# A change to a kernel

A Trainium2 kernel in raw Bass for eight cores. Each change is traced through the code before it is run; then its result is given, and at the end why.

## The inputs

From the reference program:

~~~python
D_MODEL = 1024
BATCH = 8
SEQ = 2048
DEPTH = 1
D_MIX = D_MODEL
FOX_HEADS = 8
FOX_HEAD_DIM = 64
FOX_WIDTH = FOX_HEADS * FOX_HEAD_DIM
MLSTM_HEADS = 4
MLSTM_HEAD_DIM = 128
MLSTM_WIDTH = MLSTM_HEADS * MLSTM_HEAD_DIM
MLSTM_CONV = 4
MLSTM_CHUNK = 64
Q_BLOCK = 128
IN_COLS = 3 * FOX_WIDTH + FOX_HEADS + 3 * MLSTM_WIDTH + 2 * MLSTM_HEADS + MLSTM_WIDTH
D_FF = 2816
FFN_CONV = 3
N_MOD = 6
EPS = 1e-6
def setup_inputs(seed: int = 0) -> dict:
    key = jax.random.key(seed)
    ks = jax.random.split(key, 24)
    f32 = jnp.float32
    nrm = lambda k, shape: jax.random.normal(k, shape, f32)
    x = nrm(ks[0], (BATCH, SEQ, D_MODEL))
    c = nrm(ks[1], (BATCH, D_MODEL))
    w_ada = nrm(ks[2], (DEPTH, D_MODEL, N_MOD * D_MODEL)) * (0.5 * D_MODEL ** -0.5)
    b_ada = 0.02 * nrm(ks[3], (DEPTH, N_MOD * D_MODEL))
    g_pre_mix = 1.0 + 0.05 * nrm(ks[4], (DEPTH, D_MODEL))
    g_post_mix = 1.0 + 0.05 * nrm(ks[5], (DEPTH, D_MODEL))
    w_in = nrm(ks[6], (DEPTH, D_MODEL, IN_COLS)) * D_MODEL ** -0.5
    b_gate = jnp.concatenate([
        3.0 + 0.5 * nrm(ks[7], (DEPTH, FOX_HEADS)),
        0.1 * nrm(ks[8], (DEPTH, MLSTM_HEADS)),
        3.0 + 0.5 * nrm(ks[9], (DEPTH, MLSTM_HEADS))],
        axis=-1)
    mlstm_conv_w = nrm(ks[10], (DEPTH, MLSTM_CONV, 2 * MLSTM_WIDTH)) * MLSTM_CONV ** -0.5
    mlstm_conv_b = 0.02 * nrm(ks[11], (DEPTH, 2 * MLSTM_WIDTH))
    g_mlstm_head = 1.0 + 0.05 * nrm(ks[12], (DEPTH, MLSTM_WIDTH))
    w_out = nrm(ks[13], (DEPTH, D_MIX, D_MODEL)) * D_MIX ** -0.5
    g_pre_ffn = 1.0 + 0.05 * nrm(ks[14], (DEPTH, D_MODEL))
    g_post_ffn = 1.0 + 0.05 * nrm(ks[15], (DEPTH, D_MODEL))
    w_up = nrm(ks[16], (DEPTH, D_MODEL, 2 * D_FF)) * D_MODEL ** -0.5
    ffn_conv_w = nrm(ks[17], (DEPTH, FFN_CONV, 2 * D_FF)) * FFN_CONV ** -0.5
    ffn_conv_b = 0.02 * nrm(ks[18], (DEPTH, 2 * D_FF))
    w_down = nrm(ks[19], (DEPTH, D_FF, D_MODEL)) * D_FF ** -0.5
    return {"x": x, "c": c, "w_ada": w_ada, "b_ada": b_ada, "g_pre_mix": g_pre_mix,
            "g_post_mix": g_post_mix, "w_in": w_in, "b_gate": b_gate, "mlstm_conv_w": mlstm_conv_w,
            "mlstm_conv_b": mlstm_conv_b, "g_mlstm_head": g_mlstm_head, "w_out": w_out,
            "g_pre_ffn": g_pre_ffn, "g_post_ffn": g_post_ffn, "w_up": w_up, "ffn_conv_w": ffn_conv_w,
            "ffn_conv_b": ffn_conv_b, "w_down": w_down}
~~~

## The kernel

This version passes the check below. Parts that the changes do not touch are left out, as marked.

~~~python
import math
from contextlib import ExitStack
import numpy as np
import concourse.bass as bass
import concourse.mybir as mybir
from concourse.bass_utils import run_bass_kernel_spmd
F32 = mybir.dt.float32
BF16 = mybir.dt.bfloat16
AF = mybir.ActivationFunctionType
ALU = mybir.AluOpType
NCORES = 8
SEQ = 2048
DM = 1024
DFF = 2816
EPS = 1e-6
# ... lines 16 to 22 left out
C_MCW = 88
C_MCB = 120
C_GMH = 128
C_FCW = 132
# ... lines 27 to 29 left out
def build_nc(debug_taps=False):
# ... lines 31 to 37 left out
    d_wout = nc.dram_tensor("wout", [8 * 128, 1024], F32, kind="ExternalInput").ap()
# ... lines 39 to 49 left out
    with ExitStack() as st:
        def sem(name):
            return st.enter_context(nc.semaphore(name))
        def sbt(stack, name, F, dt):
            return stack.enter_context(nc.sbuf_tensor("sb_" + name, [128, F], dt))
        def AP(t, F, off, dims, p0=0, npart=128):
            return bass.AP(t, p0 * F + off, [[F, npart]] + [list(d) for d in dims])
        PSALL = st.enter_context(nc.psum_tensor("ps", [128, 4096], F32))
        PS = [PSALL[:, i * 512:(i + 1) * 512] for i in range(8)]
# ... lines 59 to 67 left out
        AR = sbt(st, "AR", 8 * 2048, BF16)
# ... lines 69 to 73 left out
        ident_b = cb[:, 0:128]
# ... lines 75 to 114 left out
        with ExitStack() as phB:
# ... lines 116 to 131 left out
            with ExitStack() as ph:
# ... lines 133 to 156 left out
                s_vps = sem("pe_v")
# ... lines 158 to 231 left out
                def pe_proj(blk, s):
                    bank = pe_bank(12 * blk + s)
                    if s < 8:
# ... lines 235 to 237 left out
                        for kc in range(8):
                            if s == 0:
                                pe.wait_ge(s_h, 8 * blk + kc + 1)
                            i = pe.matmul(bank, W[ch][:, kc * 128:(kc + 1) * 128], hblk(kc, blk),
                                          start=(kc == 0), stop=(kc == 7))
                        i.then_inc(s_kps if s % 2 == 0 else s_qps, 1)
                    else:
# ... lines 245 to 247 left out
                        for kc in range(8):
                            i = pe.matmul(bank, BIGA[:, kc * 2048 + tt * 128: kc * 2048 + (tt + 1) * 128],
# ... lines 250 to 260 left out
                def pe_f():
# ... lines 262 to 288 left out
                    for idx in range(len(items) + LA):
                        if idx < len(items):
# ... lines 291 to 300 left out
                            if diag:
                                i = pe.matmul(PS[idx % 4][:, 0:128], ident_b, trineg_b, start=False, stop=True)
# ... lines 303 to 321 left out
                def act_square(blk):
# ... lines 323 to 325 left out
                    act.activation(SQ[:, 0:4096], XB[blk % 2], AF.Square).then_inc(s_sq, 1)
                def act_rstd(blk):
# ... lines 328 to 332 left out
                    act.activation(RSTD[:, 0:512], RSTD[:, 0:512], AF.Exp, scale=-0.5).then_inc(s_rstd, 1)
                def act_q(blk, ch):
                    bank = PS[(12 * blk + 2 * ch + 1) % 4]
                    act.wait_ge(s_qps, 4 * blk + ch + 1)
                    for hh in range(2):
                        hq = 2 * ch + hh
                        act.activation(QZ[hh * 64:(hh + 1) * 64, hq * 2048 + blk * 512: hq * 2048 + (blk + 1) * 512],
                                       bank[hh * 64:(hh + 1) * 64, :], AF.Identity, scale=0.125).then_inc(s_qz, 1)
                def act_f():
# ... lines 342 to 347 left out
                    for blk in range(4):
                        if blk < 3:
                            act_square(blk + 1)
                        else:
                            act.wait_ge(s_g, 2)
                            act.activation(SPc[:, 0:256], GX[:, 0:256], AF.Exp, scale=-1.0).then_inc(s_ga, 1)
# ... lines 354 to 360 left out
                        for tt in range(blk * 4, blk * 4 + 4):
                            act.wait_ge(s_vps, tt + 1)
                            act.activation(AP(VA, 16384, tt * 1024, [[256, 4], [1, 64]]),
                                           AP(PSALL, 4096, (tt % 4) * 512, [[128, 4], [1, 64]]), AF.Copy).then_inc(s_va, 1)
# ... lines 365 to 372 left out
                def dve_xn(blk, c):
                    dve.wait_ge(s_rstd, blk + 1)
                    xs = XB[blk % 2][:, c * 512:(c + 1) * 512]
                    dve.tensor_tensor(xs, xs, RSTD[:, 0:512], ALU.mult).then_inc(s_xn, 1)
                def dve_h(blk, c):
                    dve.wait_ge(s_xn, blk * 8 + c + 1)
                    dve.tensor_scalar(hblk(c, blk), XB[blk % 2][:, c * 512:(c + 1) * 512], der[:, c:c + 1], modT[:, c:c + 1],
                                      ALU.mult, ALU.add).then_inc(s_h, 1)
# ... lines 381 to 389 left out
                def dve_vcopy(tt):
                    dve.wait_ge(s_va, tt + 1)
                    dve.tensor_copy(AP(VA, 16384, tt * 1024 + 128 + 64, [[256, 4], [1, 64]]),
                                    AP(PSALL, 4096, (tt % 4) * 512 + 64, [[128, 4], [1, 64]])).then_inc(s_vd, 1)
                def dve_gates1():
# ... lines 395 to 397 left out
                    dve.tensor_tensor(AP(GX, 256, 0, [[16, 16], [1, 16]]), AP(GT, 256, 0, [[16, 16], [1, 16]]),
                                      AP(smalls, NSM, C_BG, [[0, 16], [1, 16]]), ALU.add).then_inc(s_g, 1)
                    dve.memset(OFFS[:, 0:16], 0.0).then_inc(s_g, 1)
                def dve_gates2():
                    dve.wait_ge(s_gcum, 1)
                    for j in range(16):
                        dve.wait_ge(s_g, 3 + j)
                        dve.tensor_tensor(OFFS[:, (j + 1) * 16:(j + 2) * 16], PS[7][:, j * 16:(j + 1) * 16],
                                          OFFS[:, j * 16:(j + 1) * 16], ALU.add).then_inc(s_g, 1)
                    dve.wait_ge(s_g, 19)
                    dve.tensor_tensor(AP(MID, 128, 0, [[16, 8], [1, 16]]), AP(OFFS, 272, 0, [[32, 8], [1, 16]]),
                                      AP(OFFS, 272, 32, [[32, 8], [1, 16]]), ALU.add).then_inc(s_g, 1)
                    dve.tensor_tensor(CS[:, 0:256], PS[6][:, 0:256], OFFS[:, 0:256], ALU.add).then_inc(s_g, 1)
                    dve.wait_ge(s_g, 20)
                    dve.tensor_scalar(MID[:, 0:128], MID[:, 0:128], 0.5, None, ALU.mult).then_inc(s_g, 1)
                def dve_gates3():
                    dve.wait_ge(s_g, 22)
                    for j in range(16):
                        dve.tensor_tensor(AP(BIASF, 1024, j * 64, [[8, 8], [1, 8]]),
                                          AP(CS, 256, j * 16, [[0, 8], [1, 8]]),
                                          AP(MID, 128, 0, [[16, 8], [1, 8]]), ALU.subtract).then_inc(s_g, 1)
                def dve_gates4():
                    dve.tensor_tensor(AP(AI, 64, 0, [[4, 16], [1, 4]]), AP(CS, 256, 12, [[16, 16], [1, 4]]),
                                      AP(GX, 256, 8, [[16, 16], [1, 4]]), ALU.add).then_inc(s_g, 1)
                def dve_f():
                    dve.wait_ge(s_small, 16)
                    for s in range(16):
# ... lines 425 to 429 left out
                        if s == 8:
                            dve.wait_ge(s_mod, 8)
                            dve.scalar_tensor_tensor(der[:, 0:8], modT[:, 8:16], 1.0, smalls[:, C_GPM:C_GPM + 8],
                                                     ALU.add, ALU.mult).then_inc(s_der, 1)
# ... lines 434 to 464 left out
                    for idx in range(len(items) + LA):
                        if idx >= LA:
                            h, qb, j = items[idx - LA]
                            c, p0, rd, bn = h // 2, (h % 2) * 64, qb % 2, h * 8 + qb
                            if j == 2 * qb + 1:
# ... lines 470 to 473 left out
                                dve.tensor_tensor(OT[p0:p0 + 64, c * 2048 + qb * 256: c * 2048 + (qb + 1) * 256],
                                                  PS[4 + rd][p0:p0 + 64, 0:256], RD[rd][p0:p0 + 64, 0:256],
                                                  ALU.mult).then_inc(s_on, 1)
# ... lines 477 to 479 left out
                    dve.tensor_tensor(der[:, 8:16], modT[:, 16:24], smalls[:, C_GOM:C_GOM + 8], ALU.mult).then_inc(s_der2, 1)
                    dve.scalar_tensor_tensor(der[:, 16:24], modT[:, 32:40], 1.0, smalls[:, C_GPF:C_GPF + 8],
                                             ALU.add, ALU.mult).then_inc(s_der2, 1)
                    dve.tensor_tensor(der[:, 24:32], modT[:, 40:48], smalls[:, C_GOF:C_GOF + 8], ALU.mult).then_inc(s_der2, 1)
# ... lines 484 to 489 left out
            WOR = sbt(phB, "WOR", 8192, BF16)
            WO = WOR
            WORF = WOR[:].bitcast(F32)
            s_wo = [sem(f"dma_wo{m}") for m in range(8)]
# ... lines 494 to 496 left out
            with ExitStack() as ph:
                QKm = AR
                ACM = [WORF[:, i * 1024:(i + 1) * 1024] for i in range(3)]
                SIG = [WORF[:, 3072 + i * 512: 3584 + i * 512] for i in range(2)]
                TAILS = sbt(ph, "tails", 8 * 3, F32)
                GMB = sbt(ph, "gmb", 512, F32)
                GP = sbt(ph, "GP", 8 * 512, BF16)
                V = [sbt(ph, f"Vm{i}", 516, BF16) for i in range(3)]
                WK = [sbt(ph, f"WK{i}", 512, F32) for i in range(2)]
# ... lines 506 to 512 stand in the diff
                CB = [sbt(ph, f"CBm{i}", 516, BF16) for i in range(2)]
                A0 = sbt(ph, "A0", 129, F32)
                RWP = [sbt(ph, f"RWP{i}", 100, F32) for i in range(2)]
                RW = RWP[0][:, 32:100]
                MB = sbt(ph, "MB", 68, F32)
                GARG = sbt(ph, "GARG", 256, F32)
# ... lines 519 to 524 stand in the diff
                s_gmb = sem("dma_gmb")
                s_macc = sem("act_mconv")
                s_mtap = sem("dve_mtaps")
                s_qk = sem("act_qk")
                s_mops = sem("pe_o_tile")
                s_sig = sem("act_tanh_o")
                s_sg = sem("pool_sigmoid")
# ... lines 532 to 535 left out
                s_wk = sem("pool_wk")
                s_sp = sem("pe_s")
                s_p = sem("dve_pm")
                s_ktp = sem("pe_kt")
                s_kt = sem("act_kt")
                s_mvp = sem("pe_v_tile")
                s_mv = sem("act_v")
                s_vw = sem("pool_vw")
                s_pv = sem("pe_pv")
                s_dl = sem("pe_delta")
                s_cd = sem("pool_cdec")
                s_ct = sem("dve_ct")
# ... lines 548 to 553 stand in the diff
                s_ym = sem("dve_ym")
                s_ytp = sem("pe_yt")
                s_ot = sem("act_ot")
                def tapcum(n):
                    return 3 * min(n, 8) + 6 * max(0, n - 8)
                def bc4(t, F, c, inner):
# ... lines 560 to 571 stand in the diff
                    pool.memset(CT[:], 0.0).then_inc(s_cinit, 1)
                    pool.memset(CB[1][:], 0.0).then_inc(s_cinit, 1)
                    pool.memset(kcol[:, 3:4], math.log(EPS)).then_inc(s_cinit, 1)
                    for i in range(2):
                        pool.memset(RWP[i][0:1, 0:36], 0.0).then_inc(s_cinit, 1)
                    for i in range(3):
                        pool.memset(AP(V[i], 516, 128, [[129, 4], [1, 1]]), 1.0).then_inc(s_cinit, 1)
                    for half in range(2):
                        for i in range(8):
                            n = half * 8 + i
# ... lines 582 to 587 left out
                            pool.tensor_scalar(sg, sg, 0.5, 0.5, ALU.mult, ALU.add).then_inc(s_sg, 1)
                            pool.wait_ge(s_sg, n + 1)
                            if half == 1:
                                pool.wait_ge(s_ym, 4 * (i + 1))
                            pool.tensor_tensor(GP[:, i * 512:(i + 1) * 512], sg, GMB[:], ALU.mult).then_inc(s_gp, 1)
                        if half == 0:
                            pool.wait_ge(s_gca, 4)
                            pool.wait_ge(s_cinit, 8)
# ... lines 596 to 619 stand in the diff
                    pool.tensor_tensor(h4(WK[c % 2][:]), AP(cf, 512, 128, [[0, 4], [1, 128]]), bc4(GE, 256, WG + c * 4, 128),
                                       ALU.mult).then_inc(s_wk, 1)
                def sp_m():
                    sp.dma_start(out=GMB[:], in_=bass.AP(d_gmh, 0, [[0, 128], [1, 512]])).then_inc(s_gmb, 16)
                    for v, (src, c0) in enumerate([(der, 8), (der, 16), (modT, 24), (der, 24)]):
                        sp.dma_start(out=bass.AP(d_bc, v * 1024, [[1, 128], [128, 8]]), in_=src[:, c0:c0 + 8],
                                     allow_slow_non_contiguous=True).then_inc(s_bcw, 16)
                    sp.wait_ge(s_bcw, 64)
                    for v in range(4):
                        sp.dma_start(out=BC[v][:], in_=bass.AP(d_bc, v * 1024, [[0, 128], [1, 1024]])).then_inc(s_bc, 16)
                def pe_qk(n):
                    half, p = n // 8, n % 2
# ... lines 632 to 634 left out
                    if n == 8:
                        pe.wait_ge(s_mv, 8)
                        pe.wait_ge(s_p, 8)
                    if n == 9:
                        pe.wait_ge(s_kt, 8)
                        pe.wait_ge(s_ot, 8)
                    for b2 in range(2):
                        for kc in range(8):
                            i = pe.matmul(PS[2 * p + b2], WM[n % 4][:, kc * 128:(kc + 1) * 128], hblk(kc, 2 * half + b2),
                                          start=(kc == 0), stop=(kc == 7))
                    i.then_inc(s_mps, 1)
                def pe_o(t):
# ... lines 647 to 650 left out
                    if t == 8:
                        pe.wait_ge(s_ym, 4 * 8)
# ... lines 653 to 656 left out
                def pe_v(t):
                    if t:
                        pe.wait_ge(s_mv, t)
                    for kc in range(8):
                        i = pe.matmul(PS[0], BIGA[:, kc * 2048 + t * 128: kc * 2048 + (t + 1) * 128],
                                      WTM[:, kc * 1024: kc * 1024 + 512], start=(kc == 0), stop=(kc == 7))
                    i.then_inc(s_mvp, 1)
                def pe_yt(c):
                    pe.wait_ge(s_ym, 4 * (c + 1))
                    if c:
                        pe.wait_ge(s_ot, c)
                    for h in range(4):
                        i = pe.matmul(PS[3].bitcast(BF16)[:, h * 128:(h + 1) * 128], Y[c % 2][:, h * 128:(h + 1) * 128], ident_b,
                                      is_transpose=True)
                    i.then_inc(s_ytp, 1)
                def pe_m():
                    for half in range(2):
                        c0 = half * 8
                        for i8 in range(8):
                            pe_qk(c0 + i8)
                            if half == 1 and i8 == 0:
                                pe_yt(7)
                            if half == 0 or i8 >= 1:
                                pe_o(c0 + i8 - (1 if half else 0))
                            if half == 0 and i8 == 0:
                                pe.matmul(PS[7][0:64, 0:128], AI[:, 0:64], ident_f, is_transpose=True).then_inc(s_gcp, 1)
                            if half == 0 and i8 == 2:
# ... lines 684 to 686 left out
                            if half == 0 and i8 == 4:
                                pe.wait_ge(s_gcd, 7)
                                pe.matmul(PS[7][:, 192:260], ones_f[0:1, :], RW[0:1, 0:68], start=True, stop=True).then_inc(s_gcp, 1)
                        if half == 1:
                            pe_o(15)
                        pe.wait_ge(s_qk, 8 * (half + 1))
                        pe.wait_ge(s_sig, 8 * (half + 1))
# ... lines 694 to 744 stand in the diff
                    if n >= 3:
                        act.wait_ge(s_qk, n - 2)
                    if n < 8:
                        act.activation(TAILS[:, ch * 3:(ch + 1) * 3], PSALL[:, 1024 * p + 1021: 1024 * p + 1024], AF.Copy)
                    act.activation(ACM[n % 3], PSALL[:, 1024 * p: 1024 * (p + 1)], AF.Identity,
                                   bias=smalls[:, C_MCB + ch: C_MCB + ch + 1],
                                   scale=smalls[:, C_MCW + ch * 4 + 3: C_MCW + ch * 4 + 4]).then_inc(s_macc, 1)
                def act_silu(n):
                    half, ch = n // 8, n % 8
                    act.wait_ge(s_mtap, tapcum(n + 1))
                    act.activation(QKm[:, ch * 2048 + half * 1024: ch * 2048 + (half + 1) * 1024], ACM[n % 3],
                                   AF.Silu).then_inc(s_qk, 1)
                def act_tanh(t):
# ... lines 758 to 760 left out
                    act.activation(SIG[t % 2], PS[4 + t % 2], AF.Tanh, scale=0.5).then_inc(s_sig, 1)
                def act_v(c):
                    act.wait_ge(s_mvp, c + 1)
                    if c >= 3:
                        act.wait_ge(s_dl, c - 2)
                    act.activation(AP(V[c % 3], 516, 0, [[129, 4], [1, 128]]), h4(PS[0]), AF.Copy).then_inc(s_mv, 1)
                def act_cb(c):
                    act.wait_ge(s_ct, c + 1)
                    act.activation(CB[c % 2][:], CT[:], AF.Copy).then_inc(s_cb2, 1)
                def act_sq(c):
# ... lines 771 to 777 stand in the diff
                    act.wait_ge(s_rr, 2 * c + 1)
                    act.activation(RR[:, c * 4:(c + 1) * 4], RR[:, c * 4:(c + 1) * 4], AF.Exp, scale=-0.5).then_inc(s_rr, 1)
                def act_ot(c):
                    act.wait_ge(s_ytp, c + 1)
                    act.activation(AP(OT, 16384, 4 * 2048 + c * 128, [[2048, 4], [1, 128]]),
                                   h4(PS[3].bitcast(BF16)[:, 0:512]), AF.Copy).then_inc(s_ot, 1)
                def act_m():
                    for half in range(2):
                        c0 = half * 8
                        for i8 in range(8):
                            act_conv(c0 + i8)
                            if half == 1 and i8 == 0:
                                act_ot(7)
                            if half == 0 or i8 >= 1:
                                act_tanh(c0 + i8 - (1 if half else 0))
                            if i8:
                                act_silu(c0 + i8 - 1)
                        if half == 1:
                            act_tanh(15)
                        act_silu(c0 + 7)
                        if half == 0:
                            act.wait_ge(s_gcd, 13)
                            act.activation(GE[:, 0:64], GARG[:, 0:64], AF.Exp, bias=kcol[:, 1:2]).then_inc(s_gca, 1)
                            act.activation(GE[:, 64:128], GARG[:, 64:128], AF.Exp).then_inc(s_gca, 1)
# ... lines 802 to 826 stand in the diff
                    acc, base = ACM[n % 3], 1024 * p
                    for k in range(1, 4):
                        wcol = smalls[:, C_MCW + ch * 4 + 3 - k: C_MCW + ch * 4 + 4 - k]
                        if k > 1:
                            dve.wait_ge(s_mtap, tapcum(n) + (k - 1) * (2 if half else 1))
                        dve.scalar_tensor_tensor(acc[:, k:1024], PSALL[:, base: base + 1024 - k], wcol, acc[:, k:1024],
                                                 ALU.mult, ALU.add).then_inc(s_mtap, 1)
                        if half:
                            dve.scalar_tensor_tensor(acc[:, 0:k], TAILS[:, ch * 3 + 3 - k: ch * 3 + 3], wcol, acc[:, 0:k],
                                                     ALU.mult, ALU.add).then_inc(s_mtap, 1)
                def dve_g_a():
# ... lines 838 to 840 left out
                    dve.tensor_reduce(A0[0:64, 128:129], A0[0:64, 0:128], mybir.AxisListType.X, ALU.max).then_inc(s_gcd, 1)
                def dve_g_b():
                    dve.wait_ge(s_gcp, 2)
                    dve.wait_ge(s_cinit, 8)
# ... lines 845 to 850 left out
                def dve_g_c():
                    dve.wait_ge(s_gcp, 3)
                    dve.tensor_copy(MB[:], PS[7][:, 192:260]).then_inc(s_gcd, 1)
                    dve.wait_ge(s_gcd, 8)
                    dve.tensor_tensor(GARG[:, 0:64], AI[:, 0:64], MB[:, 4:68], ALU.subtract).then_inc(s_gcd, 1)
                    dve.tensor_tensor(GARG[:, 64:128], MB[:, 0:64], MB[:, 4:68], ALU.subtract).then_inc(s_gcd, 1)
                    dve.tensor_tensor(GARG[:, 128:192].rearrange("p (c h) -> p c h", h=4),
                                      AP(CS, 256, 12, [[16, 16], [1, 4]]), AP(MB, 68, 4, [[4, 16], [1, 4]]),
                                      ALU.subtract).then_inc(s_gcd, 1)
# ... lines 860 to 887 stand in the diff
                def dve_m():
                    for half in range(2):
                        c0 = half * 8
                        for i8 in range(8):
                            dve_taps(c0 + i8)
                            if half == 0:
                                if i8 == 0:
                                    dve_g_a()
                                if i8 == 2:
# ... lines 897 to 913 stand in the diff
                pe_m()
                act_m()
                dve_m()
                end_stage()
            ARF = AR[:].bitcast(F32)
            W = [AR[:, i * 1024:(i + 1) * 1024] for i in range(4)]
# ... lines 920 to 929 left out
            with ExitStack() as ph:
# ... lines 931 to 954 left out
                def pool_c():
# ... lines 956 to 958 left out
                    for t in range(0, 16, 2):
# ... lines 960 to 962 left out
                        pool.tensor_tensor(HB[t % 3][:], H0[t % 2][:], BC[2][:], ALU.add).then_inc(s_hbp, 1)
# ... lines 964 to 976 left out
                def pe_htrans(t):
# ... lines 978 to 983 left out
                    for c in range(8):
                        ii = pe.matmul(PS[6 + t % 2].bitcast(BF16)[:, c * 128:(c + 1) * 128], HB[t % 3][:, c * 128:(c + 1) * 128],
                                       ident_b, is_transpose=True)
                    ii.then_inc(s_tp, 1)
                def pe_c():
                    for t in range(16 + 3):
                        if t < 16:
                            if t >= 3:
                                pe.wait_ge(s_xm, t - 2)
                            for kc in range(8):
                                if t == 0:
                                    pe.wait_ge(s_wo[kc], 16)
                                for hf in range(2):
                                    ii = pe.matmul(PS[2 * (t % 3) + hf], OT[:, kc * 2048 + t * 128: kc * 2048 + (t + 1) * 128],
                                                   WO[:, kc * 1024 + hf * 512: kc * 1024 + (hf + 1) * 512],
# ... lines 999 to 1002 left out
                def act_c():
                    for t in range(16 + 3):
                        if t < 16:
                            act.wait_ge(s_ops, t + 1)
                            act.activation(JK[:], PSALL[:, 1024 * (t % 3): 1024 * (t % 3 + 1)], AF.Square, scale=1.0 / 32,
# ... lines 1008 to 1011 left out
                            act.activation(SS[:, 32 + t: 33 + t], SS[:, 32 + t: 33 + t], AF.Exp, scale=-0.5).then_inc(s_rs1, 1)
                        if 1 <= t < 17:
                            act.wait_ge(s_x1, t)
                            act.activation(JK[:], X1[(t - 1) % 3][:], AF.Square, scale=1.0 / 32,
# ... lines 1016 to 1019 left out
                            act.activation(SS[:, 47 + t: 48 + t], SS[:, 47 + t: 48 + t], AF.Exp, scale=-0.5).then_inc(s_rs2, 1)
                        if t >= 3:
                            act.wait_ge(s_tp, t - 2)
                            act.activation(AP(BIGA, 16384, (t - 3) * 128, [[2048, 8], [1, 128]]),
                                           PS[6 + (t - 3) % 2].bitcast(BF16), AF.Copy).then_inc(s_ht, 1)
                def dve_c():
                    for t in range(16 + 1):
                        if t < 16:
# ... lines 1028 to 1032 left out
                            dve.scalar_tensor_tensor(X1[t % 3][:], PSALL[:, 1024 * (t % 3): 1024 * (t % 3 + 1)],
                                                     SS[:, 32 + t: 33 + t], BC[0][:], ALU.mult, ALU.mult).then_inc(s_xm, 1)
                            dve.wait_ge(s_xm, t + 1)
                            dve.wait_ge(s_xt[t % 4], 16 * (t // 4 + 1))
                            dve.tensor_tensor(X1[t % 3][:], X1[t % 3][:], XT[t % 4][:], ALU.add).then_inc(s_x1, 1)
                        if t >= 1:
# ... lines 1039 to 1042 left out
                            dve.scalar_tensor_tensor(H0[u % 2][:], X1[u % 3][:], SS[:, 48 + u: 49 + u], BC[1][:], ALU.mult,
                                                     ALU.mult).then_inc(s_h0, 1)
                            if u % 2 == 1:
# ... lines 1046 to 1048 left out
                                dve.tensor_tensor(HB[u % 3][:], H0[u % 2][:], BC[2][:], ALU.add).then_inc(s_hbd, 1)
# ... lines 1050 to 1054 left out
        with ExitStack() as ph:
# ... lines 1056 to 1058 left out
            with ExitStack() as ph2:
# ... lines 1060 to 1063 left out
                def pool_u():
# ... lines 1065 to 1070 left out
                    for i in range(22):
# ... lines 1072 to 1080 left out
                        pool.tensor_tensor(G[:, i * 2048:(i + 1) * 2048], ACC[(2 * i) % 3][:, 0:2048],
                                           ACC[(2 * i + 1) % 3][:, 0:2048], ALU.mult).then_inc(s_gg, 1)
# ... lines 1083 to 1095 left out
                def act_acc(w, hf):
# ... lines 1097 to 1100 left out
                    act.activation(ACC[w % 3][:, hf * 1024:(hf + 1) * 1024], PSALL[:, o + hf * 1024: o + (hf + 1) * 1024],
                                   AF.Identity, bias=smalls[:, C_FCB + ch: C_FCB + ch + 1],
                                   scale=smalls[:, C_FCW + ch * 3 + 2: C_FCW + ch * 3 + 3]).then_inc(s_acc, 1)
# ... lines 1104 to 1112 left out
                def dve_u():
                    for w in range(44):
                        ch, o = up_chunk(w), 2048 * (w % 2)
                        for hf in range(2):
                            dve.wait_ge(s_acc, 2 * w + hf + 1)
                            for tap in (1, 0):
# ... lines 1119 to 1122 left out
                                dve.scalar_tensor_tensor(
                                    ACC[w % 3][:, lo:hi], PSALL[:, o + lo - sh: o + hi - sh],
                                    smalls[:, C_FCW + ch * 3 + tap: C_FCW + ch * 3 + tap + 1], ACC[w % 3][:, lo:hi],
                                    ALU.mult, ALU.add).then_inc(s_tap, 1)
# ... lines 1127 to 1130 left out
            with ExitStack() as ph2:
                BIGF = BIGA[:].bitcast(F32)
                XT = [BIGF[:, i * 1024:(i + 1) * 1024] for i in range(3)]
                Y = [BIGF[:, (3 + i) * 1024:(4 + i) * 1024] for i in range(2)]
# ... lines 1135 to 1144 left out
                def sp_store(t):
                    sp.wait_ge(s_xo, t + 1)
                    sp.dma_start(out=d_out[t * 128:(t + 1) * 128, :], in_=Y[t % 2]).then_inc(s_out[t % 2], 16)
# ... lines 1148 to 1263 left out
~~~

## The check

Each version is built for the chip and then run in the instruction-level simulator with its race detector on. The run must end, and the outputs must be finite and agree with the reference within bounds. A version can fail by a data race, a semaphore race, a deadlock, NaN or inf, wrong values, a read of memory that it has not written, or a refusal by the build. The simulator fills memory that was never written with NaN and refuses most reads of bytes that still belong to an earlier tile. The race detector takes semaphore waits and drains, with what follows from them, as order. Queue order serves between TensorE's matmuls and transposes, except in the row-tile case below; on another engine it does not order a compute instruction's write after an earlier compute instruction's read, whatever the distance. It also counts as data races, when nothing orders them, two engines on one PSUM bank and 32-partition quadrant, reads included; two matmuls from different row tiles of one tiling mode into one bank and quadrant; and two Pool instructions in which different Q7 cores both read or both write the same 16 partitions, the cores being counted from each operand's start partition. A wait on an engine's compute instruction covers its earlier compute instructions. Most reads of SBUF or PSUM bytes last written under another tensor's name are refused, padding included.

## Change 1, to the kernel above

~~~diff
--- before.py
+++ after.py
@@ -506,7 +506,7 @@
                 P = [sbt(ph, f"Pm{i}", 512, BF16) for i in range(2)]
                 KT = [sbt(ph, f"KT{i}", 512, BF16) for i in range(2)]
                 VW = [sbt(ph, f"VW{i}", 516, BF16) for i in range(2)]
-                SQ4 = [sbt(ph, f"SQ4_{i}", 516, F32) for i in range(2)]
+                SQ4 = [sbt(ph, f"SQ4_{i}", 512, F32) for i in range(2)]
                 Y = [sbt(ph, f"Ym{i}", 512, BF16) for i in range(2)]
                 CT = sbt(ph, "CT", 516, F32)
                 CD = sbt(ph, "CDm", 516, F32)
@@ -519,6 +519,7 @@
                 GE = sbt(ph, "GE", 256, F32)
                 SSQ = sbt(ph, "SSQ", 64, F32)
                 E2 = sbt(ph, "E2m", 64, F32)
+                DN = sbt(ph, "DNm", 4, F32)
                 RR = sbt(ph, "RRm", 64, F32)
                 WG, DECAY, FLOOR, WGN = 0, 64, 128, 192
                 s_cinit = sem("pool_c_init")
@@ -548,6 +549,7 @@
                 s_cb2 = sem("act_cb")
                 s_sqm = sem("act_sqm")
                 s_ssq = sem("dve_ssq")
+                s_dn = sem("dve_den")
                 s_e2 = sem("dve_e2")
                 s_tt = sem("dve_tt")
                 s_rr = sem("act_rr")
@@ -560,12 +562,13 @@
                     return AP(t, F, c, [[1, 4], [0, inner]])
                 def h129(ap):
                     return ap.rearrange("p (h l) -> p h l", h=4)
-                def num_ap(off, n):
-                    return AP(PSALL, 4096, 4 * 512 + off, [[512, 2], [129, 2], [1, n]])
-                def pairs(ap, n):
-                    return ap.rearrange("p (b h l) -> p b h l", b=2, h=2)[:, :, :, 0:n]
-                def hcol(bank, h):
-                    return PS[bank + h // 2][:, (h % 2) * 129:(h % 2) * 129 + 129]
+                def ncol(c, h):
+                    return PS[4 + c % 2][:, h * 128:(h + 1) * 128]
+                def dcol(h):
+                    return PS[6 + h // 2][:, (h % 2) * 129:(h % 2) * 129 + 129]
+                DEN = PS[6][:, 384:388]
+                def h22(ap):
+                    return ap.rearrange("p (b h l) -> p b h l", b=2, h=2)
                 def h4(ap):
                     return ap.rearrange("p (h l) -> p h l", h=4)
                 def pool_m():
@@ -596,24 +599,32 @@
                         else:
                             pool.wait_ge(s_qk, 16)
                             pool.wait_ge(s_gp, 16)
-                            for m in range(8):
-                                pool.dma_start(out=WO[:, m * 1024:(m + 1) * 1024],
-                                               in_=d_wout[m * 128:(m + 1) * 128, :]).then_inc(s_wo[m], 16)
-                        for c in range(half * 8, half * 8 + 8):
-                            if c == 0:
-                                pool_wk(0)
-                            if c < 15:
-                                pool_wk(c + 1)
-                                if c:
-                                    pool.wait_ge(s_ct, c)
-                                    pool.wait_ge(s_cb2, c)
-                                pool.tensor_tensor(h129(CD[:]), h129(CT[:]), bc4(GE, 256, DECAY + (c + 1) * 4, 129),
-                                                   ALU.mult).then_inc(s_cd, 1)
-                                pool.wait_ge(s_mv, c + 1)
-                                if c >= 2:
-                                    pool.wait_ge(s_dl, c - 1)
-                                pool.tensor_tensor(h129(VW[c % 2][:]), h129(V[c % 3][:]), bc4(GE, 256, WGN + c * 4, 129),
-                                                   ALU.mult).then_inc(s_vw, 1)
+                        c0 = half * 8
+                        pool_wk(c0)
+                        pool_vw(c0)
+                        pool_cd(c0)
+                        pool_wk(c0 + 1)
+                        for c in range(c0, c0 + 8):
+                            if c + 1 < min(15, c0 + 8):
+                                pool_vw(c + 1)
+                                pool_cd(c + 1)
+                            if c + 2 < c0 + 8:
+                                pool_wk(c + 2)
+                            if half == 1 and c - c0 < 4:
+                                for m in range(2 * (c - c0), 2 * (c - c0) + 2):
+                                    pool.dma_start(out=WO[:, m * 1024:(m + 1) * 1024],
+                                                   in_=d_wout[m * 128:(m + 1) * 128, :]).then_inc(s_wo[m], 16)
+                def pool_cd(c):
+                    if c:
+                        pool.wait_ge(s_ct, c)
+                    pool.tensor_tensor(h129(CD[:]), h129(CT[:]), bc4(GE, 256, DECAY + (c + 1) * 4, 129),
+                                       ALU.mult).then_inc(s_cd, 1)
+                def pool_vw(c):
+                    pool.wait_ge(s_mv, c + 1)
+                    if c >= 2:
+                        pool.wait_ge(s_dl, c - 1)
+                    pool.tensor_tensor(h129(VW[c % 2][:]), h129(V[c % 3][:]), bc4(GE, 256, WGN + c * 4, 129),
+                                       ALU.mult).then_inc(s_vw, 1)
                 def pool_wk(c):
                     if c >= 2:
                         pool.wait_ge(s_p, c - 1)
@@ -694,51 +705,62 @@
                         if half == 0:
                             pe.wait_ge(s_gcd, 13)
                         pe_v(c0)
+                        pe_s(c0)
+                        pe_kt(c0)
+                        pe_v(c0 + 1)
                         for c in range(c0, c0 + 8):
-                            if c:
-                                pe.wait_ge(s_p, c)
-                            for h in range(4):
-                                i = pe.matmul(PS[1][:, h * 128:(h + 1) * 128],
-                                              QKm[:, (4 + h) * 2048 + c * 128: (4 + h) * 2048 + (c + 1) * 128],
-                                              QKm[:, h * 2048 + c * 128: h * 2048 + (c + 1) * 128], start=True, stop=True)
-                            i.then_inc(s_sp, 1)
-                            if c:
-                                pe.wait_ge(s_kt, c)
-                            for h in range(4):
-                                i = pe.matmul(PS[2].bitcast(BF16)[:, h * 128:(h + 1) * 128],
-                                              QKm[:, (4 + h) * 2048 + c * 128: (4 + h) * 2048 + (c + 1) * 128], ident_b,
-                                              is_transpose=True)
-                            i.then_inc(s_ktp, 1)
-                            if c + 1 < c0 + 8:
-                                pe_v(c + 1)
                             pe.wait_ge(s_p, c + 1)
                             pe.wait_ge(s_mv, c + 1)
+                            if c >= 2:
+                                pe.wait_ge(s_ym, 4 * (c - 1))
                             if c:
-                                pe.wait_ge(s_ym, 4 * c)
+                                pe.wait_ge(s_ct, c)
+                                pe.wait_ge(s_dn, c)
+                                pe.wait_ge(s_cb2, c)
+                            else:
+                                pe.wait_ge(s_cinit, 8)
                             for h in range(4):
-                                pe.matmul(hcol(4, h), P[c % 2][:, h * 128:(h + 1) * 128], V[c % 3][:, h * 129:(h + 1) * 129],
-                                          start=True, stop=False, skip_group_check=True)
-                                if h == 0:
-                                    if c:
-                                        pe.wait_ge(s_cb2, c)
-                                    else:
-                                        pe.wait_ge(s_cinit, 8)
-                                i = pe.matmul(hcol(4, h), QKm[:, h * 2048 + c * 128: h * 2048 + (c + 1) * 128],
-                                              CB[(c + 1) % 2][:, h * 129:(h + 1) * 129], start=False, stop=True,
+                                p_h, q_h = P[c % 2][:, h * 128:(h + 1) * 128], QKm[:, h * 2048 + c * 128: h * 2048 + (c + 1) * 128]
+                                v_h, c_h = V[c % 3][:, h * 129:(h + 1) * 129], CB[(c + 1) % 2][:, h * 129:(h + 1) * 129]
+                                pe.matmul(ncol(c, h), p_h, v_h[:, 0:128], start=True, stop=False, skip_group_check=True)
+                                pe.matmul(DEN[:, h:h + 1], p_h, v_h[:, 128:129], start=True, stop=False, skip_group_check=True)
+                                pe.matmul(ncol(c, h), q_h, c_h[:, 0:128], start=False, stop=True, skip_group_check=True)
+                                i = pe.matmul(DEN[:, h:h + 1], q_h, c_h[:, 128:129], start=False, stop=True,
                                               skip_group_check=True)
                             i.then_inc(s_pv, 1)
                             if c < 15:
                                 pe.wait_ge(s_kt, c + 1)
                                 pe.wait_ge(s_vw, c + 1)
-                                if c:
-                                    pe.wait_ge(s_ct, c)
                                 for h in range(4):
-                                    i = pe.matmul(hcol(6, h), KT[c % 2][:, h * 128:(h + 1) * 128],
-                                                  VW[c % 2][:, h * 129:(h + 1) * 129], start=True, stop=True)
+                                    i = pe.matmul(dcol(h), KT[c % 2][:, h * 128:(h + 1) * 128],
+                                                  VW[c % 2][:, h * 129:(h + 1) * 129], start=True, stop=True,
+                                                  skip_group_check=True)
                                 i.then_inc(s_dl, 1)
-                            if c > c0:
-                                pe_yt(c - 1)
+                            if c + 1 < c0 + 8:
+                                pe_s(c + 1)
+                                pe_kt(c + 1)
+                            if c - 2 >= c0:
+                                pe_yt(c - 2)
+                            if c + 2 < c0 + 8:
+                                pe_v(c + 2)
+                        pe_yt(c0 + 6)
                     pe_yt(15)
+                def pe_s(c):
+                    if c:
+                        pe.wait_ge(s_p, c)
+                    for h in range(4):
+                        i = pe.matmul(PS[1][:, h * 128:(h + 1) * 128],
+                                      QKm[:, (4 + h) * 2048 + c * 128: (4 + h) * 2048 + (c + 1) * 128],
+                                      QKm[:, h * 2048 + c * 128: h * 2048 + (c + 1) * 128], start=True, stop=True)
+                    i.then_inc(s_sp, 1)
+                def pe_kt(c):
+                    if c:
+                        pe.wait_ge(s_kt, c)
+                    for h in range(4):
+                        i = pe.matmul(PS[2].bitcast(BF16)[:, h * 128:(h + 1) * 128],
+                                      QKm[:, (4 + h) * 2048 + c * 128: (4 + h) * 2048 + (c + 1) * 128], ident_b,
+                                      is_transpose=True)
+                    i.then_inc(s_ktp, 1)
                 def act_conv(n):
                     p, ch = n % 2, n % 8
                     act.wait_ge(s_mps, n + 1)
@@ -771,7 +793,7 @@
                     act.wait_ge(s_pv, c + 1)
                     if c >= 2:
                         act.wait_ge(s_tt, c - 1)
-                    act.activation(pairs(SQ4[c % 2][:], 129), num_ap(0, 129), AF.Square, scale=128.0 ** -0.5).then_inc(s_sqm, 1)
+                    act.activation(SQ4[c % 2][:], PS[4 + c % 2], AF.Square, scale=128.0 ** -0.5).then_inc(s_sqm, 1)
                 def act_r(c):
                     act.wait_ge(s_tt, c + 1)
                     act.activation(RR[:, c * 4:(c + 1) * 4], RR[:, c * 4:(c + 1) * 4], AF.Ln).then_inc(s_rr, 1)
@@ -802,25 +824,28 @@
                             act.activation(GE[:, 128:192], GARG[:, 128:192], AF.Exp, bias=kcol[:, 3:4], scale=2.0).then_inc(s_gca, 1)
                             act.activation(GE[:, 192:252], GARG[:, 192:252], AF.Exp, bias=kcol[:, 1:2]).then_inc(s_gca, 1)
                         act_v(c0)
+                        act_kt(c0)
+                        act_v(c0 + 1)
                         for c in range(c0, c0 + 8):
                             if c > c0:
-                                act_cb(c - 1)
-                            act.wait_ge(s_ktp, c + 1)
-                            if c >= 2:
-                                act.wait_ge(s_dl, c - 1)
-                            act.activation(KT[c % 2][:], PS[2].bitcast(BF16)[:, 0:512], AF.Copy).then_inc(s_kt, 1)
-                            if c > c0:
                                 act_r(c - 1)
+                            act_sq(c)
+                            if c < 15:
+                                act_cb(c)
                             if c + 1 < c0 + 8:
-                                act_v(c + 1)
-                            if c >= c0 + 2:
+                                act_kt(c + 1)
+                            if c - 2 >= c0:
                                 act_ot(c - 2)
-                            act_sq(c)
-                        if half == 0:
-                            act_cb(c0 + 7)
+                            if c + 2 < c0 + 8:
+                                act_v(c + 2)
                         act_r(c0 + 7)
                         act_ot(c0 + 6)
                     act_ot(15)
+                def act_kt(c):
+                    act.wait_ge(s_ktp, c + 1)
+                    if c >= 2:
+                        act.wait_ge(s_dl, c - 1)
+                    act.activation(KT[c % 2][:], PS[2].bitcast(BF16)[:, 0:512], AF.Copy).then_inc(s_kt, 1)
                 def dve_taps(n):
                     half, p, ch = n // 8, n % 2, n % 8
                     dve.wait_ge(s_macc, n + 1)
@@ -860,28 +885,42 @@
                     dve.wait_ge(s_gcd, 11)
                     dve.tensor_scalar(GARG[:, 128:192], GARG[:, 128:192], 50.0, None, ALU.min).then_inc(s_gcd, 1)
                     dve.tensor_tensor(GARG[:, 192:252], AI[:, 0:60], MB[:, 8:68], ALU.subtract).then_inc(s_gcd, 1)
+                def dve_den(c):
+                    dve.wait_ge(s_pv, c + 1)
+                    if c >= 2:
+                        dve.wait_ge(s_rr, 2 * (c - 1))
+                    dve.tensor_copy(DN[:], DEN).then_inc(s_dn, 1)
                 def dve_norm_m(c):
                     c4 = slice(c * 4, (c + 1) * 4)
-                    sq = h129(SQ4[c % 2][:])
+                    dve.wait_ge(s_dn, c + 1)
+                    dve.scalar_tensor_tensor(E2[:, c4], DN[:], EPS, DN[:], ALU.mult, ALU.mult).then_inc(s_e2, 1)
+                    dve.wait_ge(s_e2, 2 * c + 1)
+                    dve.tensor_tensor(E2[:, c4], E2[:, c4], GE[:, FLOOR + c * 4: FLOOR + c * 4 + 4], ALU.max).then_inc(s_e2, 1)
                     dve.wait_ge(s_sqm, c + 1)
-                    dve.tensor_reduce(SSQ[:, c4], sq[:, :, 0:128], mybir.AxisListType.X, ALU.add).then_inc(s_ssq, 1)
-                    dve.scalar_tensor_tensor(E2[:, c4], AP(SQ4[c % 2], 516, 128, [[129, 4]]), 128.0 * EPS,
-                                             GE[:, FLOOR + c * 4: FLOOR + c * 4 + 4], ALU.mult, ALU.max).then_inc(s_e2, 1)
+                    dve.tensor_reduce(SSQ[:, c4], h4(SQ4[c % 2][:]), mybir.AxisListType.X, ALU.add).then_inc(s_ssq, 1)
                     dve.wait_ge(s_ssq, c + 1)
-                    dve.wait_ge(s_e2, c + 1)
+                    dve.wait_ge(s_e2, 2 * (c + 1))
                     dve.tensor_tensor(RR[:, c4], SSQ[:, c4], E2[:, c4], ALU.add).then_inc(s_tt, 1)
                 def dve_state(c):
                     dve.wait_ge(s_dl, c + 1)
                     dve.wait_ge(s_cd, c + 1)
-                    dve.tensor_tensor(CT[:].rearrange("p (b l) -> p b l", b=2), CD[:].rearrange("p (b l) -> p b l", b=2),
-                                      AP(PSALL, 4096, 6 * 512, [[512, 2], [1, 258]]), ALU.add).then_inc(s_ct, 1)
+                    if c:
+                        dve.wait_ge(s_cb2, c)
+                    dve.tensor_tensor(h22(CT[:]), h22(CD[:]), AP(PSALL, 4096, 6 * 512, [[512, 2], [129, 2], [1, 129]]),
+                                      ALU.add).then_inc(s_ct, 1)
+                def dve_p(c):
+                    dve.wait_ge(s_sp, c + 1)
+                    dve.wait_ge(s_wk, c + 1)
+                    if c >= 2:
+                        dve.wait_ge(s_pv, c - 1)
+                    dve.tensor_tensor(P[c % 2][:], PS[1], WK[c % 2][:], ALU.mult).then_inc(s_p, 1)
                 def dve_y(c):
                     dve.wait_ge(s_rr, 2 * (c + 1))
                     dve.wait_ge(s_gp, 8 * (c // 8 + 1))
                     if c >= 2:
                         dve.wait_ge(s_ytp, c - 1)
                     for h in range(4):
-                        dve.scalar_tensor_tensor(Y[c % 2][:, h * 128:(h + 1) * 128], hcol(4, h)[:, 0:128],
+                        dve.scalar_tensor_tensor(Y[c % 2][:, h * 128:(h + 1) * 128], ncol(c, h),
                                                  RR[:, c * 4 + h: c * 4 + h + 1],
                                                  GP[:, (c % 8) * 512 + h * 128: (c % 8) * 512 + (h + 1) * 128],
                                                  ALU.mult, ALU.mult).then_inc(s_ym, 1)
@@ -897,17 +936,16 @@
                                     dve_g_b()
                                 if i8 == 4:
                                     dve_g_c()
+                        dve_p(c0)
                         for c in range(c0, c0 + 8):
-                            if c > c0:
-                                dve_state(c - 1)
-                            dve.wait_ge(s_sp, c + 1)
-                            dve.wait_ge(s_wk, c + 1)
-                            dve.tensor_tensor(P[c % 2][:], PS[1], WK[c % 2][:], ALU.mult).then_inc(s_p, 1)
+                            if c < 15:
+                                dve_state(c)
+                            dve_den(c)
+                            if c + 1 < c0 + 8:
+                                dve_p(c + 1)
                             if c > c0:
                                 dve_y(c - 1)
                             dve_norm_m(c)
-                        if half == 0:
-                            dve_state(c0 + 7)
                         dve_y(c0 + 7)
                 pool_m()
                 sp_m()
~~~

### Trace

1. Hunks in order.
   - `SQ4` shrinks from 516 to 512 columns; new `DN` (4 fp32) and semaphore `s_dn`.
   - `num_ap`, `pairs` and `hcol` go. `ncol(c,h)` is bank 4+c%2, `dcol(h)` is banks 6/7, and `DEN` is bank 6 columns 384:388.
   - Pool: `pool_cd`/`pool_vw` split out, `wk` two chunks ahead, `WO` DMAs spread over four trips.
   - PE: `pe_s`/`pe_kt` run one chunk ahead, `pe_v` two, `pe_yt` two behind; new waits.
   - ACT: `act_sq` on one bank, `act_kt` split out, `act_cb(c)` inside the loop.
   - DVE: `dve_den`, `dve_p`, `E2` in two steps, `dve_state(c)` inside its own trip.

2. Written bits. For head h the PE issues num start, DEN start, num accumulate, DEN accumulate. Does one start spoil an open group? The skill's PSUM page says `first_mm` clears bits over the whole 2 KiB bank, not the data. Between the num start and its accumulate only bank 6 is written; between the DEN pair only bank 4 or 5 is. Head h+1's start clears the bits of a finished head, whose data stays. The delta matmuls in bank 6 use columns 0:258 and start=True, so DEN's finished data at 384:388 also survives. Values hold.

3. Bank 4+c%2. PE at c=2 rewrites bank 4; `pe.wait_ge(s_ym, 4 * (c - 1))` is 4, so `dve_y(0)` has finished. That followed `s_rr` 2, hence `s_tt` 1, hence `act_sq(0)`. At c=0,1 the earlier readers are the tanh instructions, covered by `s_sig` 8; at c=8 by `s_sig` 16. `pe_o(8)` waits `s_ym` 32, after `dve_y(7)` and `act_sq(7)`. `act_sq(c)` and `dve_y(c)` on one bank are separated by `s_rr` 2(c+1).

4. Banks 6/7. Can the DVE read DEN while the PE writes the delta into the same bank? `dve_den(c)` waits only `s_pv` c+1, but `dve_state(c)` stands before it and waits `s_dl` c+1, after which PE writes neither bank until trip c+1. That trip waits `s_ct` ≥ c+1 and `s_dn` ≥ c+1 (in its own index, `s_ct, c` and `s_dn, c`). At c=15 there is no delta, so `s_pv` 16 suffices. The gate use of bank 7 ends before `s_gcd` 13, which the PE waits for.

5. Banks 0 to 3. `pe_s(c+1)` waits `s_p` c+1, `pe_kt(c+1)` waits `s_kt` c+1, `pe_v(t)` waits `s_mv` t, `pe_yt(c)` waits `s_ot` c. At the half boundary `pe_qk(8)` has `s_mv` 8 and `s_p` 8; `pe_qk(9)` has `s_kt` 8 and `s_ot` 8. Each bank has its reader waited for.

6. `DN` has one copy: may `dve_den(c)` overwrite it while `norm(c-1)` reads? Queue order gives nothing here, and the `s_rr` 2(c-1) wait reaches only norm(c-2). But only the first E2 instruction reads `DN`, and right after it stands `dve.wait_ge(s_e2, 2 * c + 1)` on the DVE itself, so that read is complete before `dve_den` of the next trip. `s_e2` rises by 2 a chunk: 1 and 2 at c=0, 31 and 32 at c=15, matching the waits.

7. `GE[FLOOR]` is now read before the `s_sqm` wait. Is it written by then? `dve_p(0)` waited `s_wk` 1, and Pool passed `s_gca` 4 before any `wk`. All four GE activations are done. Arithmetic: formerly den²/128 × 128·EPS, now (DN·EPS)·DN; equal.

8. State chain. `pool_cd(c)` waits `s_ct` c, which covers its read of CT and the reuse of CD. Its old `s_cb2` wait went, but it only reads CT, so nothing is lost. `dve_state(c)` writes CT after `s_cd` c+1 (Pool's read) and `s_cb2` c (`act_cb(c-1)`'s read). `act_cb(c)` writes `CB[c%2]`, last read by pv(c-1); it follows `act_sq(c)`, which waited `s_pv` c+1. PE at c reads `CB[(c+1)%2]` after `s_cb2` c; at c=0 `s_cinit` 8 covers the memset, and also the ones columns of V.

9. Other buffers.
   - `VW[c%2]`, `KT[c%2]`: `s_dl` c-1.
   - `V[c%3]`: `act_v(c)` waits `s_dl` c-2; delta(c-3) itself waited for vw(c-3), so Pool's read is covered.
   - `P[c%2]`: `s_pv` c-1. `WK`: `s_p` c-1. `Y`: `s_ytp` c-1. `SQ4`: `s_tt` c-1, and all 512 columns are written and reduced.
   - `WO` overlays ACM/SIG; DMAs still follow `s_qk` 16 and `s_gp` 16. Trips 0..3 give m = 0..7, each once. The f32 to bf16 cast stays on Pool's queue, as the skill's DMA page requires.

10. Counts. vw and cd: 0..7 in the first half, 8..14 in the second (`min(15, 16)`), 15 each; deltas, `s_ct` and `s_cb2` are also 15. wk: c0, c0+1, then to c0+7, 16 in all. v: the same. yt: 0..5, 6, then 7 in half 1, 8..13, 14, 15; `act_ot` runs the same sequence.

11. Deadlock, first trips. PE: v0 s0 kt0 v1, pv0, dl0, s1, kt1, v2. ACT: v0 kt0 v1, sq0, cb0, kt1, v2. DVE: p0, state0, den0, p1, norm0. Pool: wk0 vw0 cd0 wk1, vw1, cd1, wk2. pv1 needs p1 (from s1), state0, den0, cb0: all precede. dl1 needs kt1 and vw1 (v1): available.
    Trip c=5: pv5 needs p5 (DVE trip 4, from s5 in PE trip 4 and wk5 in Pool trip 3), y3 (DVE trip 4, needing r3 at the head of ACT trip 4, needing norm3 in DVE trip 3). p5 also waits `s_pv` 4. No edge runs forward. `v7` in PE trip 5 needs `act_v(6)` from ACT trip 4, whose `ot2` needs yt2 in PE trip 4, before PE's v6. Consistent.
    Last: y15 needs r15, after the ACT loop, from norm15; yt15 then ot15. At the boundary r7 follows norm7, y7 follows r7, and yt7 comes in half 1 after `pe_qk(8)`, which needs none of them beyond `s_mv` and `s_p`.

12. Operands. A one-column moving operand and a [128,1] fp32 PSUM output are element-aligned. `dve_den` and `dve_state` each take one PSUM input. The state pattern `[[512,2],[129,2],[1,129]]` pairs with `h22` of 516 columns. SBUF loses 32 bytes and gains 16 plus padding. The removed helpers have no use in printed lines; a few lines of this phase are left out. New functions are defined before `pool_m()` and `pe_m()` are called.

13. Weighing. No fault was found. The riskiest new access is DEN sharing bank 6 with the delta; it is closed by the `s_dl` wait in `dve_state` ahead of `dve_den` and by `pe.wait_ge(s_dn, c)`. Next is single-copy `DN`, closed by the `s_e2` wait. The forecast is that the version passes.

Verdict before the run: it passes the check (chance of passing: 90 in 100).

### Result

The version passed the check. It also gave the right result on a Trainium2 chip.

## Why change 1 passed

A near version failed with a data race:

~~~text
PsumBankConflict: PSUM bank conflict (core 0): Activation READ(ps) and the earlier PE WRITE(ps) both use PSUM bank 4, partitions 0-31, and nothing orders them: the earlier instruction is PE instruction #2438 and engine Activation is only synchronized with PE instructions through #2437.
Prior Instruction I-6184 :  PE Matmult out=[dt.float32@ps_set+2306:[[4096, 128], [1, 129]]] in=[dt.bfloat16@sb_VW0_set:[[516, 128], [1, 129]], dt.bfloat16@sb_KT0_set:[[512, 128], [1, 128]]] start_tensor_calc=True stop_tensor_calc=True tile_size=(128, 128) tile_position=(0, 0) 
[cut]
~~~

From that version to this one (the hunks that bear on the fault; 5 others are left out):

~~~diff
--- before.py
+++ after.py
@@ -561,12 +563,11 @@
                 def h129(ap):
                     return ap.rearrange("p (h l) -> p h l", h=4)
-                def num_ap(c):
-                    return AP(PSALL, 4096, (4 + 2 * (c % 2)) * 512, [[512, 2], [129, 2], [1, 129]])
-                def pairs(ap):
+                def ncol(c, h):
+                    return PS[4 + c % 2][:, h * 128:(h + 1) * 128]
+                def dcol(h):
+                    return PS[6 + h // 2][:, (h % 2) * 129:(h % 2) * 129 + 129]
+                DEN = PS[6][:, 384:388]
+                def h22(ap):
                     return ap.rearrange("p (b h l) -> p b h l", b=2, h=2)
-                def ncol(c, h):
-                    return PS[4 + 2 * (c % 2) + h // 2][:, (h % 2) * 129:(h % 2) * 129 + 129]
-                def dcol(h):
-                    return PS[4 + h][:, 258:387]
                 def h4(ap):
                     return ap.rearrange("p (h l) -> p h l", h=4)
@@ -713,14 +714,17 @@
                             if c >= 2:
                                 pe.wait_ge(s_ym, 4 * (c - 1))
+                            if c:
+                                pe.wait_ge(s_ct, c)
+                                pe.wait_ge(s_dn, c)
+                                pe.wait_ge(s_cb2, c)
+                            else:
+                                pe.wait_ge(s_cinit, 8)
                             for h in range(4):
-                                pe.matmul(ncol(c, h), P[c % 2][:, h * 128:(h + 1) * 128], V[c % 3][:, h * 129:(h + 1) * 129],
-                                          start=True, stop=False, skip_group_check=True)
-                                if h == 0:
-                                    if c:
-                                        pe.wait_ge(s_cb2, c)
-                                    else:
-                                        pe.wait_ge(s_cinit, 8)
-                                i = pe.matmul(ncol(c, h), QKm[:, h * 2048 + c * 128: h * 2048 + (c + 1) * 128],
-                                              CB[(c + 1) % 2][:, h * 129:(h + 1) * 129], start=False, stop=True,
+                                p_h, q_h = P[c % 2][:, h * 128:(h + 1) * 128], QKm[:, h * 2048 + c * 128: h * 2048 + (c + 1) * 128]
+                                v_h, c_h = V[c % 3][:, h * 129:(h + 1) * 129], CB[(c + 1) % 2][:, h * 129:(h + 1) * 129]
+                                pe.matmul(ncol(c, h), p_h, v_h[:, 0:128], start=True, stop=False, skip_group_check=True)
+                                pe.matmul(DEN[:, h:h + 1], p_h, v_h[:, 128:129], start=True, stop=False, skip_group_check=True)
+                                pe.matmul(ncol(c, h), q_h, c_h[:, 0:128], start=False, stop=True, skip_group_check=True)
+                                i = pe.matmul(DEN[:, h:h + 1], q_h, c_h[:, 128:129], start=False, stop=True,
                                               skip_group_check=True)
                             i.then_inc(s_pv, 1)
@@ -792,5 +794,5 @@
                     if c >= 2:
                         act.wait_ge(s_tt, c - 1)
-                    act.activation(pairs(SQ4[c % 2][:]), num_ap(c), AF.Square, scale=128.0 ** -0.5).then_inc(s_sqm, 1)
+                    act.activation(SQ4[c % 2][:], PS[4 + c % 2], AF.Square, scale=128.0 ** -0.5).then_inc(s_sqm, 1)
                 def act_r(c):
                     act.wait_ge(s_tt, c + 1)
@@ -884,13 +886,19 @@
                     dve.tensor_scalar(GARG[:, 128:192], GARG[:, 128:192], 50.0, None, ALU.min).then_inc(s_gcd, 1)
                     dve.tensor_tensor(GARG[:, 192:252], AI[:, 0:60], MB[:, 8:68], ALU.subtract).then_inc(s_gcd, 1)
+                def dve_den(c):
+                    dve.wait_ge(s_pv, c + 1)
+                    if c >= 2:
+                        dve.wait_ge(s_rr, 2 * (c - 1))
+                    dve.tensor_copy(DN[:], DEN).then_inc(s_dn, 1)
                 def dve_norm_m(c):
                     c4 = slice(c * 4, (c + 1) * 4)
-                    sq = h129(SQ4[c % 2][:])
+                    dve.wait_ge(s_dn, c + 1)
+                    dve.scalar_tensor_tensor(E2[:, c4], DN[:], EPS, DN[:], ALU.mult, ALU.mult).then_inc(s_e2, 1)
+                    dve.wait_ge(s_e2, 2 * c + 1)
+                    dve.tensor_tensor(E2[:, c4], E2[:, c4], GE[:, FLOOR + c * 4: FLOOR + c * 4 + 4], ALU.max).then_inc(s_e2, 1)
                     dve.wait_ge(s_sqm, c + 1)
-                    dve.tensor_reduce(SSQ[:, c4], sq[:, :, 0:128], mybir.AxisListType.X, ALU.add).then_inc(s_ssq, 1)
-                    dve.scalar_tensor_tensor(E2[:, c4], AP(SQ4[c % 2], 516, 128, [[129, 4]]), 128.0 * EPS,
-                                             GE[:, FLOOR + c * 4: FLOOR + c * 4 + 4], ALU.mult, ALU.max).then_inc(s_e2, 1)
+                    dve.tensor_reduce(SSQ[:, c4], h4(SQ4[c % 2][:]), mybir.AxisListType.X, ALU.add).then_inc(s_ssq, 1)
                     dve.wait_ge(s_ssq, c + 1)
-                    dve.wait_ge(s_e2, c + 1)
+                    dve.wait_ge(s_e2, 2 * (c + 1))
                     dve.tensor_tensor(RR[:, c4], SSQ[:, c4], E2[:, c4], ALU.add).then_inc(s_tt, 1)
                 def dve_state(c):
@@ -899,5 +907,5 @@
                     if c:
                         dve.wait_ge(s_cb2, c)
-                    dve.tensor_tensor(h129(CT[:]), h129(CD[:]), AP(PSALL, 4096, 4 * 512 + 258, [[512, 4], [1, 129]]),
+                    dve.tensor_tensor(h22(CT[:]), h22(CD[:]), AP(PSALL, 4096, 6 * 512, [[512, 2], [129, 2], [1, 129]]),
                                       ALU.add).then_inc(s_ct, 1)
                 def dve_p(c):
@@ -933,4 +941,5 @@
                             if c < 15:
                                 dve_state(c)
+                            dve_den(c)
                             if c + 1 < c0 + 8:
                                 dve_p(c + 1)
~~~

The skill's PSUM page and the stated check agree: two engines may not touch one bank and 32-partition quadrant unordered, even at disjoint columns.

The near version broke this. Its `dcol(h)` was `PS[4 + h][:, 258:387]`, so the deltas wrote banks 4 to 7, while `num_ap(c)` let `act_sq` read banks 4 and 5, or 6 and 7. The message's out offset 2306 is 4·512 + 258, head 0's delta. `VW0` and `KT0` make the chunk even. ACT is ordered only through #2437, likely the last numerator matmul counted by `s_pv`; #2438 is the delta right behind it.

Here the square reads only `PS[4 + c % 2]`, and deltas go to banks 6 and 7. Within a half the next PE writer of that bank is chunk c+2, held in its own index by `pe.wait_ge(s_ym, 4 * (c - 1))`; after chunks 6 and 7 it is `pe_o`, which at t = 8 first waits for `s_ym` 32.

The weakest place is DEN, which shares bank 6 with the deltas. Of the PE's counts `dve_den` itself waits only for `s_pv`, but `dve_state(c)` stands before it with `dve.wait_ge(s_dl, c + 1)`. Chunk 15 has no delta. The next chunk's matmuls wait for `s_ct` and `s_dn`. A version without that order is not run.

The trace in hindsight. Steps 3 and 4 decided it: within a half the square's bank has no PE writer until chunk c+2, and DEN is read only after the deltas of its own chunk. Step 2 rightly keeps the numerator's and DEN's written bits apart by bank. Recounted: `s_e2` reaches 32, deltas and `s_ct` 15, `wk` 16, `s_cinit` 8. One clause is false as written: step 4 says that `dve_den(c)` waits only `s_pv` c+1, but from chunk 2 on it also waits `s_rr` 2(c-1), as step 6 says. That wait does not order it after the deltas of chunk c, so step 4's conclusion stands. Step 11 on `pe_qk(8)` and step 12 on removed helpers leaned partly on left-out lines; the passing build and run settle both for this version, as well as the deadlock question. The chip run gave the right result too.

To carry over. When matmul outputs are moved among PSUM banks, list for each bank every engine that reads it and the next PE write, and check that either the reader's semaphore covers that write or the PE waits for the reader before it; a count on one PE instruction does not cover the ones issued after it. Disjoint columns do not help.
